# A change to a kernel

A Trainium2 kernel in raw Bass. Each change is traced through the code before it is run; then its result is given, and at the end why.

## The inputs

From the reference program:

~~~python
D_MODEL = 1024
BATCH = 1
SEQ = 256
DEPTH = 2
LRU_WIDTH = D_MODEL // 2
LRU_HEADS = 8
LRU_HEAD_DIM = LRU_WIDTH // LRU_HEADS
CONV_WIDTH = 4
LRU_C = 8.0
RWKV_WIDTH = D_MODEL // 2
RWKV_HEAD_DIM = 64
RWKV_HEADS = RWKV_WIDTH // RWKV_HEAD_DIM
DECAY_LORA = 64
AAA_LORA = 64
GATE_LORA = 128
RWKV_IN = 3 * RWKV_WIDTH + DECAY_LORA + AAA_LORA + GATE_LORA
EVEN_IN = 2 * LRU_WIDTH + RWKV_IN
GN_EPS = 64e-5
DIFF_HEAD_DIM = 64
DIFF_HEADS = D_MODEL // (2 * DIFF_HEAD_DIM)
DIFF_V_DIM = 2 * DIFF_HEAD_DIM
QKV_DIM = 2 * DIFF_HEADS * 2 * DIFF_HEAD_DIM + DIFF_HEADS * DIFF_V_DIM
ROPE_DIM = DIFF_HEAD_DIM // 4
ROPE_THETA = 500000.0
Q_BLOCK = 128
FFN_DIM = 2816
N_EXPERTS = 8
TOP_K = 2
EXPERT_DIM = 3584
RMS_EPS = 1e-6
F32 = jnp.float32
HEAD_DIM = 64
H_MLA = 8
H_MOBA = 8
MLA_WIDTH = H_MLA * HEAD_DIM
MOBA_WIDTH = H_MOBA * HEAD_DIM
D_MIX = MLA_WIDTH + MOBA_WIDTH
Q_LORA = 256
KV_LORA = 128
NOPE_DIM = 64
ROPE_DIM_2 = 32
V_DIM = HEAD_DIM
QK_DIM = NOPE_DIM + ROPE_DIM_2
def setup_inputs(seed=0):
    out = dict(first_inputs(seed))
    for name, value in second_inputs(seed + 1).items():
        if name != "x":
            out[name + "_2"] = value
    return out
def setup_inputs(seed=0):
    import zlib
    import numpy as np
    out = dict(_drawn_inputs(seed))
    spreads = {}
    factors = {'e_gate_a_b': 8.0,
     'e_gate_x_b': 8.0,
     'e_k_k': 5.003,
     'e_k_a': 2.867,
     'e_gn_w': 3.784,
     'e_gn_b': 3.861,
     'o_k_norm': 3.204,
     'o_lambda_q1': 2.719,
     'o_subln': 4.035,
     'norm_g_2': 8.0,
     'b_ada_2': 8.0,
     'mla_q_norm_g_2': 8.0,
     'mla_w_uq_2': 2.847,
     'mla_kv_norm_g_2': 8.0,
     'mla_q_g_2': 8.0,
     'mla_k_g_2': 8.0,
     'moba_q_g_2': 8.0,
     'moba_k_g_2': 8.0,
     'rel_bias_2': 4.944}
    for name, (base, spread) in spreads.items():
        noise = np.random.default_rng([zlib.crc32(name.encode()), seed]).standard_normal(out[name].shape)
        drawn = base * np.exp(spread * noise) if base else spread * noise
        out[name] = __import__('jax').numpy.asarray(drawn.astype(out[name].dtype))
    for name, factor in factors.items():
        out[name] = (out[name] * factor).astype(out[name].dtype)
    return out
~~~

## The kernel

This version passes the check below. Parts that the changes do not touch are left out, as marked.

~~~python
import math
from contextlib import ExitStack
import numpy as np
import concourse.bass as bass
from concourse import mybir
F32 = mybir.dt.float32
F32R = mybir.dt.float32r
I32 = mybir.dt.int32
U32 = mybir.dt.uint32
ALU = mybir.AluOpType
ACT = mybir.ActivationFunctionType
AX = mybir.AxisListType.X
P = 128
T = 256
TT = T // P
D = 1024
KD = D // P
# ... lines 18 to 37 left out
HEAD_PAIR = (2048, 0)
BASE_PAIRS = [(4096, 6144), (8192, 10240)]
FIRST_PAIRS = [(IN_BIG + 9728, IN_BIG + 11776), (IN_BIG + 13824, IN_BIG + 15872)]
FFN_PAIRS = [(IN_BIG, IN_BIG + 2048), (IN_BIG + 4096, IN_BIG + 6144)]
QKV_PAIRS = [(IN_BIG + 16384, IN_BIG + 18432), (IN_BIG + 20480, IN_BIG + 22528)]
# ... lines 43 to 107 left out
        self.bank = []
        self.index = {}
    def add(self, name, who, bank=None):
# ... lines 111 to 114 left out
        earlier = [j for j in range(i) if self.bank[j] == self.bank[i]]
# ... lines 116 to 121 left out
FFN_CHUNKS = [(0, FFN % BANK)] + [(FFN % BANK + c * BANK, BANK) for c in range(FFN // BANK)]
LEVELS = (2, 4, 8, 16, 32)
ADA_W = 2048
# ... lines 125 to 130 left out
    add = plan.add
# ... lines 132 to 194 left out
    last = len(FFN_CHUNKS) - 1
# ... lines 196 to 325 left out
        self.before = []
# ... lines 327 to 352 left out
def make_halves(I):
    halves = Halves()
    base, qkv, head = BASE_PAIRS, QKV_PAIRS, HEAD_PAIR
# ... lines 356 to 376 left out
    for c in QKV_ORDER:
        halves.over_k(("qkv", c), I["o_w_qkv"][0], c * BANK, BANK, ("qkv", c, TT - 1))
    for j in range(2):
        for c in range(2):
            src = I["o_w_o"][0][j * W:(j + 1) * W, c * BANK:(c + 1) * BANK].rearrange("(k p) n -> p k n", p=P)
            halves.add(("w_o", c, j), [KD // 2, BANK], src, ("w_o", c, TT - 1) if j else None)
    z0, z1 = Z_PAIRS
    b0, b1 = base
    for l in range(DEPTH2):
# ... lines 386 to 397 left out
        for j in (1, 0):
            for c in range(2):
                src = I["w_out_2"][l][j * W:(j + 1) * W, c * BANK:(c + 1) * BANK].rearrange("(k p) n -> p k n", p=P)
                halves.add(("wo2", l, c, j), [KD // 2, BANK], src, None if j else ("w_out", l, c, TT - 1))
# ... lines 402 to 431 left out
class Chain:
    def __init__(self, eng, own):
        self.eng, self.own, self.made = eng, own, {}
    def __call__(self, instruction, to=None):
        sem = self.own if to is None else to
# ... lines 437 to 446 left out
def build(nc, I, consts, buckets, out):
# ... lines 448 to 450 left out
    with ctx:
# ... lines 452 to 465 left out
        XT = sb("XT", [P, KD, T])
        YT = sb("YT", [P, KD, T])
        BIAS = sb("BIAS", [P, NE, T])
        big_base = nc.sbuf_base
        assert xn_base % 8192 == 0 and xt_base % 8192 == 0 and big_base % 8192 == 0
# ... lines 471 to 473 left out
        ROUTER = sb("ROUTER", [P, KD, NE])
# ... lines 475 to 478 left out
        bank = ctx.enter_context(nc.psum_tensor("bank", [P, 8 * BANK], F32))
        banks = [bank[:, i * BANK:(i + 1) * BANK] for i in range(8)]
        def R(at, n):
            assert at + n <= 25930
            return BIG[:, 12288 + at:12288 + at + n]
        def cst(name):
            at, n = WHERE[name]
            return CST[:, at:at + n]
# ... lines 487 to 490 left out
        def small(n):
            small_at[0] += n
            assert small_at[0] <= 768
            return SM[:, small_at[0] - n:small_at[0]]
        IDENT = cst("ident")
        filled = sem("bank_filled")
# ... lines 497 to 505 left out
        ada_used = sem("ada_slot_used")
# ... lines 507 to 599 left out
        def fill(pe, name):
            i = PLAN.index[name]
            before = PLAN.emptied_before(i)
            if before is not None:
                pe.wait_ge(emptied[before[0]], before[1])
            return banks[PLAN.bank[i]]
# ... lines 606 to 681 left out
        ADAW = [R(10240 + ADA_W * i, ADA_W) for i in range(ADA_SLOTS)]
        ADAS = [R(16384, ADA_W), R(8192, ADA_W), R(14336, ADA_W)]
# ... lines 684 to 686 left out
        XGH = v3(split_part("expert_x_high", 12288 + 16384, 1024), KD)
        XGL = v3(split_part("expert_x_low", 12288 + 17408, 1024), KD)
# ... lines 689 to 699 left out
        XTH = v3(split_part("x_high", 0, 2048, xn_base), KD)
        XTL = v3(split_part("x_low", 0, 2048, xt_base), KD)
# ... lines 702 to 775 left out
        s_cc = small(KD)
        s_mod = small(48)
        s_gs = small(KD)
# ... lines 779 to 782 left out
        for c in range(EC + 1):
            for kind, c_ in (("G", c), ("Up", c), ("Dn", c - 1)):
# ... lines 785 to 788 left out
        assert N_SPLIT % E_SLOTS == 0
# ... lines 790 to 797 left out
        for c in range(EC + 1):
# ... lines 799 to 809 left out
            if c < EC:
                for h in range(halves_of(c)):
                    E_PLAN.add(("Up", c, h), "v")
# ... lines 813 to 819 left out
        def e_at(kind, c, j=None):
            return E_TILES.index((kind, c, last_of(c) if j is None else j))
# ... lines 822 to 862 left out
        def expert_loads(sp):
            wait_used(sp, halves.index["qkv", QKV_ORDER[5], 1])
# ... lines 865 to 887 left out
        def _(sp):
            sp.dma_start(X[:, :, :], I["x"][0].rearrange("(m p) d -> p m d", p=P)).then_inc(x_loaded, 16)
            sp.dma_start(CST[:, 0:P], consts[:, 0:P]).then_inc(ident_loaded, 16)
            for i, (name, dims, src, at) in enumerate(halves.rows):
                if name == ("G", 0, 0):
                    sp.wait_ge(yT_ready, 1)
                elif name == ("qkv", QKV_ORDER[2], 0):
                    sp.wait_ge(filled, PLAN.filled(("hT", len(FFN_CHUNKS) - 1, 1)))
                elif name == ("qkv", QKV_ORDER[2], 1):
# ... lines 897 to 908 left out
                if halves.before[i] is not None:
# ... lines 910 to 918 left out
        def _(pool):
# ... lines 920 to 943 left out
            assert len(loads) == N_SMALL
# ... lines 945 to 961 left out
            def modulation_weights(first, end):
                for q in range(first, end):
                    i, k = divmod(q, KD)
                    if q >= ADA_SLOTS:
                        pool.wait_ge(ada_used, q - ADA_SLOTS + 1)
                    for h in range(2):
                        l, n0 = divmod(i * ADA_W + h * 1024, 3 * D)
# ... lines 969 to 971 left out
            pool.wait_ge(filled, PLAN.filled(("Up", 0, 1)))
            modulation_weights(0, ADA * KD)
# ... lines 974 to 985 left out
        def _(pe):
            mm = nc.tensor.matmul
# ... lines 988 to 996 left out
            def x_scaled(n, tag):
                pe.wait_ge(rms_diag, n)
                for u in range(4):
                    b = fill(pe, (tag, "xT", u))
                    for k in range(2):
                        for m in range(TT):
                            d = 2 * u + k
                            last = mm(b[:, (2 * k + m) * P:(2 * k + m + 1) * P],
                                      X[:, m, d * P:(d + 1) * P], DIAG[:, m, :], start=True, stop=True)
                    last.then_inc(filled, 1)
            def product(name, lhs, w, n, kt):
                b = fill(pe, name)
# ... lines 1009 to 1017 stand in the diff
            def by_token(name, tile, n, ready=None, between=None):
                b = [fill(pe, name + (m,))[:, 0:n] for m in range(TT)]
                for j in range(2):
                    if ready is not None:
                        ready(j)
                    high, low = split_half(pe, tile + (j,))
                    for m in range(TT):
                        if (j, m) == (0, 1) and between is not None:
                            between()
                        t = slice(m * P, (m + 1) * P)
                        for k in range(4):
                            x = 4 * j + k
                            signal = (filled if j else first_half_used if m else None) if k == 3 else None
                            three_passes(b[m], XTH[:, x, t], high[:, k, :], XTL[:, x, t], low[:, k, :],
                                         x == 0, x == KD - 1, signal)
            def transposed(tag):
                return lambda j: wait_taken(pe, tag + (2 * j + 1,))
            def to_channels(name, units, src):
                for u in range(units):
                    b = fill(pe, name + (u,))
                    for rows, at, a in src(u):
                        last = nc.tensor.transpose(b[0:rows, at:at + P], a, IDENT)
                    last.then_inc(filled, 1)
            def mod_gate(l):
                for n in range(2):
                    b = fill(pe, ("mod_gate", l, n))
                    for j in range(4):
                        col = s_mod[:, 24 * l + 16 + 4 * n + j:24 * l + 17 + 4 * n + j]
                        last = mm(b[:, j * P:(j + 1) * P], col.broadcast_to([P, P]), IDENT, start=True, stop=True)
# ... lines 1047 to 1056 left out
            def w_in(c, j):
# ... lines 1058 to 1062 left out
                for u in units:
                    b = w_in_banks[u]
                    for i in range(2):
                        w = slice((2 * (u % 2) + i) * P, (2 * (u % 2) + i + 1) * P)
                        for k in range(4):
                            x = 4 * j + k
                            end = k == 3 and i == 1
                            signal = (filled if j else first_half_used if u == units[-1] else None) if end else None
                            three_passes(b[:, i * T:(i + 1) * T], high[:, k, w], XTH[:, x, :],
                                         low[:, k, w], XTL[:, x, :], x == 0 and i == 0, end and j == 1,
                                         signal, check=False)
            def lru_gates():
                pe.wait_ge(lru_w_loaded, 16 * 4)
                pe.wait_ge(conv_ready, 1)
                for u in range(4):
                    w = (GAW, GXW)[u // 2]
                    b = fill(pe, ("lru_gate", u))
                    for j in range(2):
                        c = 2 * (u % 2) + j
                        last = mm(b[:, j * T:(j + 1) * T], w[:, c, :], XC[:, c, :], start=True, stop=True)
                    last.then_inc(filled, 1)
            def loras():
                pe.wait_ge(small_loaded, 16 * N_SMALL)
                pe.wait_ge(lora_in, 2)
                for u in range(4):
# ... lines 1088 to 1090 left out
                    for j in range(2):
                        c = 2 * (u % 2) + j
                        last = mm(b[:, j * T:(j + 1) * T], WLA[rows, c * P:(c + 1) * P], src, start=True, stop=True)
                    last.then_inc(filled, 1)
            def gates_g():
                for u in range(2):
                    b = fill(pe, ("gate_g", u))
                    for j in range(2):
                        c = 2 * u + j
                        last = mm(b[:, j * T:(j + 1) * T], WG2[:, c * P:(c + 1) * P], SXG, start=True, stop=True)
                    last.then_inc(filled, 1)
            def key_sums():
# ... lines 1103 to 1105 left out
                for tt in range(TT):
                    for c in range(4):
                        at = 8 * tt + 2 * c
                        last = mm(b[:, at:at + 2], TMP[:, c, tt * P:(tt + 1) * P], cst("same_head")[:, 0:P:HALF],
                                  start=True, stop=True)
                last.then_inc(filled, 1)
            def key_norms():
                pe.wait_ge(key_roots, 1)
                for u in range(2):
                    b = fill(pe, ("key_norm", u))
                    for j in range(2):
                        for tt in range(TT):
                            at = (8 * tt + 2 * (2 * u + j)) * HALF
                            last = mm(b[:, j * T + tt * P:j * T + (tt + 1) * P], KX[:, at:at + P], IDENT,
                                      start=True, stop=True)
                    last.then_inc(filled, 1)
            def bonuses():
                pe.wait_ge(key_squares, 5)
                for u in range(2):
                    b = fill(pe, ("bonus", u))
                    for j in range(2):
                        last = mm(b[:, j * T:(j + 1) * T], cst("same_head"), TMP[:, 2 * u + j, :],
                                  start=True, stop=True)
                    last.then_inc(filled, 1)
            def rows_by_token(units):
                for u in units:
                    src = (KB, KT, PS[:, 8:12, :])[u // 2]
                    b = fill(pe, ("by_token", u))
# ... lines 1134 to 1155 left out
            def head_blocks(name, tt, lhs, rhs, n):
                b = [fill(pe, (name, tt, q)) for q in range(2)]
                for c in range(4):
                    for q in range(2):
                        for k in range(2):
                            r, t = slice(HALF * q, HALF * q + HALF), slice(tt * P + HALF * k, tt * P + HALF * k + HALF)
                            last = mm(b[q][HALF * k:HALF * k + HALF, c * n:(c + 1) * n], lhs(r, c, t), rhs(r, c, t),
# ... lines 1163 to 1174 left out
            for n, s in enumerate(LEVELS):
                for gr in range(4):
                    pe.wait_ge(inverse_in, 4 * n + gr + 1)
                    b = fill(pe, ("U", s, gr))
                    for i in range(4):
                        for r in chunks:
                            last = mm(b[r, i * HALF:(i + 1) * HALF], AM[r, 4 * gr + i, :], YI[r, 4 * gr + i, :],
                                      start=True, stop=True)
                    last.then_inc(filled, 1)
                for gr in range(4):
                    wait_taken(pe, ("U", s, gr))
                    for name in ("dY", "dX"):
# ... lines 1187 to 1189 left out
                        for i in range(4):
                            k = 4 * gr + i
                            lhs, rhs = (XI, UU) if name == "dY" else (UU, XI)
                            for r in chunks:
                                last = mm(b[r, i * HALF:(i + 1) * HALF], lhs[r, k, :], rhs[r, k, :],
# ... lines 1195 to 1197 left out
            mm(b[0:NE, 0:BIAS_ROW], s_relb[0:32, :], BUCK[0:32, :], start=True, stop=True).then_inc(filled, 1)
            def from_values(tt):
                for name, w in (("ZV", 0), ("OV", 1)):
                    b = fill(pe, (name, tt))
                    for h in range(8):
                        for r in chunks:
                            last = mm(b[r, h * 64:(h + 1) * 64], CB2[r, at_head(tt, h), w * HALF:(w + 1) * HALF],
# ... lines 1205 to 1208 left out
            for c in range(4):
# ... lines 1210 to 1212 left out
                def from_state(b, w, start, stop):
                    for p, q, ch, at in heads:
                        last = mm(b[q][r, p * HALF:(p + 1) * HALF], QR[ch, p, w, t0], ST[c % 2][ch, p, :],
# ... lines 1216 to 1228 left out
                for h, (p, q, ch, at) in enumerate(heads):
                    last = mm(b[r, at], YI[r, at_head(tt, h), :], z[r, at], start=h == 0, stop=h == 7,
# ... lines 1231 to 1235 left out
                if c < 3:
                    b = fill(pe, ("dS", c))
                    for p, q, ch, at in heads:
                        to = b[ch, p * HALF:(p + 1) * HALF]
                        mm(to, TMK[r, tt, at], SAN[r, at], start=True, stop=False, skip_group_check=True)
                        last = mm(to, TMT[r, tt, at], TMV[r, tt, at], start=False, stop=True, skip_group_check=True)
                    last.then_inc(filled, 1)
                for h, (p, q, ch, at) in enumerate(heads):
                    last = mm(out[q][r, p * HALF:(p + 1) * HALF], B1T[r, at_head(tt, h), :], SAN[r, at],
# ... lines 1245 to 1248 left out
            def w_out_half(c, j, between=None):
# ... lines 1250 to 1252 left out
                for m in range(TT):
                    if m and between is not None:
                        between()
                    t = slice(m * P, (m + 1) * P)
                    for k in range(4):
                        x = 4 * j + k
                        signal = (filled if j else first_half_used if m else None) if k == 3 else None
                        three_passes(w_out_banks[c][m], XTH[:, x, t], high[:, k, :], XTL[:, x, t], low[:, k, :],
                                     x == 0, x == KD - 1, signal)
# ... lines 1262 to 1276 left out
            w_out_half(0, 1)
            w_out_half(1, 1, first_columns_after_w_out)
            def second_columns(tag, row):
                wait_taken(pe, row)
                x_columns(tag, 1)
            def ffn_hidden(c):
                for m in range(TT):
                    b = fill(pe, ("hT", c, m))
                    wait_taken(pe, ("Up", c, m))
                    for k in range(FFN_CHUNKS[c][1] // P):
                        last = nc.tensor.transpose(b[:, k * P:(k + 1) * P], HH[:, m, k * P:(k + 1) * P], IDENT)
                    last.then_inc(filled, 1)
# ... lines 1289 to 1297 stand in the diff
                wait_taken(pe, ("hT", c, 1))
                high, low = split_half(pe, ("Dn", c, n))
                for m in range(TT):
                    if m and between is not None:
                        between()
                    for k in range(kt):
                        three_passes(b[m], HTH[c % 2][:, m, k, :], high[:, k, :], HTL[c % 2][:, m, k, :], low[:, k, :],
                                     k == 0, k == kt - 1, filled if k == kt - 1 else None)
            last_c = len(FFN_CHUNKS) - 1
            for c, (_, w) in enumerate(FFN_CHUNKS):
                by_token(("G", c), ("G", c), w, None if c else transposed(("ffn", "xT")),
                         None if c else lambda: second_columns("ffn", ("w_out", 1, 1)))
                if c:
                    ffn_hidden(c - 1)
                if c == last_c - 1:
                    modulation(0)
                by_token(("Up", c), ("Up", c), w)
                if c:
                    ffn_down(c - 1, 0)
                    if c == last_c:
                        ffn_hidden(c)
                        modulation(1)
                    ffn_down(c - 1, 1)
            ffn_down(last_c, 0)
            def first_columns():
                wait_taken(pe, ("Dn", last_c, 0, 1))
                x_columns("mix1", 0)
            ffn_down(last_c, 1, first_columns)
            for c in QKV_ORDER[:3]:
                by_token(("qkv", c), ("qkv", c), BANK, None if c else transposed(("mix1", "xT")),
                         None if c else lambda: second_columns("mix1", ("Dn", last_c, 1, 1)))
            open_banks = {}
            def unit(name, j, m, signal_half=True):
                if j == 0:
                    open_banks[name, m] = fill(pe, name + (m,))
                b = open_banks[name, m]
                high, low = split_half(pe, name + (j,))
                t = slice(m * P, (m + 1) * P)
                for k in range(4):
                    x = 4 * j + k
                    signal = (filled if j else first_half_used if m else None) if k == 3 else None
                    three_passes(b, XTH[:, x, t], high[:, k, :], XTL[:, x, t], low[:, k, :], x == 0, x == KD - 1, signal)
            def qkv_unit(n):
                c, j, m = QKV_UNITS[n]
                unit(("qkv", c), j, m)
            def heads_to_channels(hf):
                pe.wait_ge(diff_ready, hf + 1)
                for u in range(4 * hf, 4 * hf + 4):
                    b = fill(pe, ("qkT", u))
                    for j in range(2):
                        at = u % 4 // 2 * D + (4 * hf + u % 2 * 2 + j) * P
                        for m in range(TT):
                            last = nc.tensor.transpose(b[:, (2 * j + m) * P:(2 * j + m + 1) * P],
                                                       QKVB[:, m, at:at + P], IDENT)
                    last.then_inc(filled, 1)
                for u in (4 * hf + 2, 4 * hf + 3):
                    wait_taken(pe, ("qkT", u))
            def scores(u):
                qk = QKT[u // 4]
                b = [fill(pe, ("diff", "scores", u, c)) for c in range(2)]
                for m in range(TT):
                    w = (m + 1) * P
                    for c in range(2):
                        r = slice(64 * c, 64 * c + 64)
                        done = mm(b[c][:, m * P:m * P + w], qk[r, u % 4, m * P:(m + 1) * P], qk[r, 4 + u % 4, 0:w],
# ... lines 1363 to 1372 left out
            def values(u):
                wait_taken(pe, ("diff", "weightsT", u, 1))
                for m in range(TT):
                    b = fill(pe, ("diff", "values", u, m))
                    for c in range(2):
                        for k in range(m + 1):
                            last = mm(b[:, c * (P + 1):(c + 1) * (P + 1)], PT[:, u % 2, c, m + k, :], DIFF_V[k][:, u, :],
                                      start=k == 0, stop=k == m)
                    last.then_inc(filled, 1)
            def o_to_channels(units):
                pe.wait_ge(o_scaled, units[0] // 2 + 1)
                for u in units:
                    b = fill(pe, ("oT", u))
                    for j in range(2):
                        for m in range(TT):
# ... lines 1388 to 1395 stand in the diff
            scores(0)
            scores(1)
            for n in range(8, 12):
                qkv_unit(n)
            heads_to_channels(1)
            for u in range(UNITS + 1):
                if u < UNITS - 2:
                    scores(u + 2)
# ... lines 1404 to 1410 left out
            for c, j, m in W_O_UNITS:
                unit(("w_o", c), j, m)
            wait_taken(pe, ("mod", 2))
# ... lines 1414 to 1416 left out
            unit(("w_o", 0), 1, 0)
            unit(("w_o", 0), 1, 1)
            unit(("w_o", 1), 1, 0)
            wait_taken(pe, ("w_o", 0, 1))
            x_columns("moe", 0)
            unit(("w_o", 1), 1, 1)
# ... lines 1423 to 1427 left out
            def routed(m, ks):
                for k in ks:
                    last = mm(logits[:, m * NE:(m + 1) * NE], XT[:, k, m * P:(m + 1) * P], ROUTER[:, k, :],
                              start=(m, k) == (0, 0), stop=(m, k) == (TT - 1, KD - 1), skip_group_check=True)
# ... lines 1432 to 1439 left out
            routed(0, range(4, KD))
            routed(1, range(4, KD)).then_inc(filled, 1)
            b = fill(pe, "places")
            pe.wait_ge(choices, 1)
            for at, parts in ((0, (("before", 0),)), (NE, (("ones", 0), ("before", 1))),
                              (2 * NE, (("ones", 0), ("ones", 1)))):
                for i, (a, m) in enumerate(parts):
                    last = mm(b[:, at:at + NE], cst(a), s_mask[:, m, :], start=i == 0, stop=i == len(parts) - 1)
# ... lines 1448 to 1450 left out
            def gathered(it, b_of):
                for u in range(2):
                    b = b_of(u)
                    for k in range(4):
                        d = 4 * u + k
                        for m in range(TT):
                            last = mm(b[:, k * P:(k + 1) * P], XN[:, m, d * P:(d + 1) * P], PSEL[:, m, :],
                                      start=m == 0, stop=m == TT - 1)
                    last.then_inc(m_filled, 1)
            def scattered(it):
                for n in range(2):
                    for m in range(TT):
                        b = e_fill(pe, it, ("Y", m, n))
                        pe.wait_ge(ye_low, it * 2 + (n + 1))
                        mm(b, E_PT[:, m, :], YEH[:, n, :], start=True, stop=False)
                        mm(b, E_PT[:, m, :], YEL[:, n, :], start=False, stop=True).then_inc(m_filled, 1)
# ... lines 1467 to 1469 left out
            def item(it, first=False):
# ... lines 1471 to 1475 left out
                def expert_product(kind, c):
# ... lines 1477 to 1480 left out
                    for j in range(last_of(c) + 1):
                        high, low = e_split_tile((kind, c, j))
                        kk = 2048 // E_CHUNKS[c]
                        for h in range(hs):
                            for k in range(kk):
                                x = kk * j + k
                                signal = None
                                if k == kk - 1:
                                    signal = m_filled if j == last_of(c) else m_first if h == hs - 1 else None
                                n = slice(h * BANK, (h + 1) * BANK)
                                three_passes(b[h], XGH[:, x, :], high[:, k, n], XGL[:, x, :], low[:, k, n],
                                             x == 0, x == KD - 1, signal)
                def expert_down(c, tiles):
                    e_wait_taken(pe, it, ("hT", c, halves_of(c) - 1))
                    for j in tiles:
                        high, low = e_split_tile(("Dn", c, j))
                        for n in range(2):
                            for k in range(2):
                                x = 2 * j + k
                                cols = slice(n * BANK, (n + 1) * BANK)
                                three_passes(banks[E_BANKS + n][:, :],
# ... lines 1502 to 1505 left out
                def expert_hidden(c):
                    for h in range(halves_of(c)):
                        b = e_fill(pe, it, ("hT", c, h))
                        e_wait_taken(pe, it, ("Up", c, h))
# ... lines 1510 to 1512 left out
                for c in range(EC):
# ... lines 1514 to 1526 left out
                    expert_product("Up", c)
# ... lines 1528 to 1545 left out
            for l in range(DEPTH2):
                x_scaled(2 + l, ("h", l))
                def z_chunk(c, ready=None):
                    by_token(("z", l, c), ("z", l, c), HEAD0 if c == 0 else BANK, ready)
# ... lines 1550 to 1561 left out
                def scores(u):
                    g = u % 4
                    b = [fill(pe, ("pair", l, "scores", u, c)) for c in range(2)]
                    for m in range(TT):
                        q = slice(m * P, (m + 1) * P)
                        w = (m + 1) * P
                        for c in range(2):
# ... lines 1569 to 1573 left out
                            done = mm(b[c][:, m * P:m * P + w], queries, keys, start=True, stop=True)
# ... lines 1575 to 1584 left out
                def values(u):
# ... lines 1586 to 1588 left out
                    for m in range(TT):
                        for c in range(2):
                            h = 2 * g + c
                            at = (2 * m + c) * 65
                            for k in range(m + 1):
                                v_ = MOBA_V[k][:, h, :] if u < 4 else KV[:, k, h * P + 63:(h + 1) * P]
                                last = mm(b[:, at:at + 65], PT2[:, u % 2, c, m + k, :], v_, start=k == 0, stop=k == m)
# ... lines 1596 to 1606 left out
                def out_product(c, j):
                    high, low = split_half(pe, ("wo2", l, c, j))
                    for m in range(TT):
# ... lines 1610 to 1612 left out
                        for k in range(4):
                            x = 4 * j + k
                            signal = (first_half_used if m else None) if j else filled
                            three_passes(out_banks[c, m], XTH[:, x, t], high[:, k, :], XTL[:, x, t], low[:, k, :],
                                         x == 4, x == 3, signal if k == 3 else None)
# ... lines 1618 to 1663 left out
        def _(v):
# ... lines 1665 to 1693 left out
            def x_out(tag, gain=None, shift=None, units=range(4)):
                for u in units:
# ... lines 1696 to 1698 left out
                    if gain is None:
                        d2 = slice(2 * u, 2 * u + 2)
                        V(tt_(XTL[:, d2, :], b.rearrange("p (g t) -> p g t", g=2), XTH[:, d2, :].bitcast(F32), SUB), ev)
                        continue
                    for k in range(2):
# ... lines 1704 to 1706 left out
                        if shift is None:
                            V(stt(XTL[:, i, :], src, gain(i), XTH[:, i, :].bitcast(F32), MUL, SUB), to)
                        else:
                            V(ts(XT[:, i, :], src, gain(i), shift(i), MUL, ADD))
                            V(tt_(XTL[:, i, :], XT[:, i, :], XTH[:, i, :].bitcast(F32), SUB), to)
# ... lines 1712 to 1744 left out
            def rotations():
# ... lines 1746 to 1748 left out
                for i, (at, w, f) in enumerate(((0, 8, "freq1"), (8, 8, "freq1"), (16, 16, "freq2"), (32, 16, "freq2"))):
                    V(ts(s_ang[:, at:at + w], cst(f), s_posf[:, i:i + 1], None, MUL))
# ... lines 1751 to 1791 left out
            def decay_sums():
                wait_taken(v, ("lora", 3))
                for c in range(4):
                    V(d.tensor_tensor_scan(CW[:, c, :], cst("restart"), TMP[:, c, :], 0.0, MUL, ADD),
# ... lines 1796 to 1866 left out
            for tt in range(TT):
                take(v, ("AB", tt, 1))
                x = bank[:, 4 * tt * BANK:(4 * tt + 2) * BANK].rearrange("p (i w t) -> p i w t", w=2, t=HALF)
                V(tt_(YI[:, blocks_of(tt), :], x[:, :, 0, :], bc(cst("join1_up"), 1, [P, 8, HALF]), MUL))
                V.twice(tt_(B1T[:, blocks_of(tt), :], x[:, :, 1, :], bc(cst("until_chunk"), 1, [P, 8, HALF]), MUL), ev)
# ... lines 1872 to 1874 left out
            def join(s, gr):
                q = slice(4 * gr, 4 * gr + 4)
                V(tt_(AM[:, q, :], AL[:, q, :], bc(cst(f"join{s}"), 1, [P, 4, HALF]), MUL), inverse_in)
            for tt in range(TT):
# ... lines 1879 to 1881 left out
                after = cst("after_chunk").unsqueeze(1).unsqueeze(1).broadcast_to([P, 2, 4, HALF])
                V.twice(tt_(AL[:, q, :].rearrange("p (q c) t -> p q c t", q=2),
                            x.rearrange("p q (c t) -> p q c t", c=4), after, MUL), ev)
                V(tt_(XI[:, q, :], AL[:, q, :], bc(cst("join1"), 1, [P, 8, HALF]), MUL))
                V(tt_(XI[:, q, :], bc(cst("ident_chunk"), 1, [P, 8, HALF]), XI[:, q, :], SUB))
                V(tt_(YI[:, q, :], bc(cst("ident_chunk"), 1, [P, 8, HALF]), YI[:, q, :], SUB))
# ... lines 1888 to 1906 left out
            def y_lows(c):
                x_lows[0] += 1
                v.wait_ge(x_high, x_lows[0])
                V(tt_(XTL[:, c:c + 4, :], YT[:, c:c + 4, :], XTH[:, c:c + 4, :].bitcast(F32), SUB), y_low)
# ... lines 1911 to 1987 left out
            V(tt_(BIAS[:, :, :], BIAS[:, :, :], bc(cst("future"), 1, [P, NE, T]), ADD))
            ada_done = [0]
            def ada(n):
                for q in range(ada_done[0], ada_done[0] + n):
                    i, k = divmod(q, KD)
                    w_ = ADAW[q % ADA_SLOTS]
                    v.wait_ge(ada_loaded[q % ADA_SLOTS], 32 * (q // ADA_SLOTS + 1))
                    if k == 0:
                        v.wait_ge(c_silu, 1)
                        V(ts(ADAS[i], w_, s_cc[:, 0:1], None, MUL), ada_used)
                    else:
                        V(stt(ADAS[i], w_, s_cc[:, k:k + 1], ADAS[i], MUL, ADD), ada_used)
                    ada_done[0] = q + 1
            def modulation(i):
                n = ADA_W // P
                V(tt_(s_mod[:, n * i:n * i + n], take(v, ("mod", i))[:, 0:n], prms("b_ada_2", n, n * i), ADD), ev)
            def hidden_low(c):
                kt = FFN_CHUNKS[c][1] // P
                for m in range(TT):
                    b = take(v, ("hT", c, m))[:, 0:kt * P].rearrange("p (k s) -> p k s", s=P)
                    x_lows[0] += 1
                    v.wait_ge(x_high, x_lows[0])
                    V(tt_(HTL[c % 2][:, m, 0:kt, :], b, HTH[c % 2][:, m, 0:kt, :].bitcast(F32), SUB), ev)
            def down(c, n):
                for m in range(TT):
                    x = X[:, m, n * BANK:(n + 1) * BANK]
                    V(tt_(x, x, take(v, ("Dn", c, n, m)), ADD), ev)
            last_c = len(FFN_CHUNKS) - 1
            for c, (_, w) in enumerate(FFN_CHUNKS):
                low(2)
                if c:
                    hidden_low(c - 1)
                else:
                    v.wait_ge(inverse_rms, 2)
                if c == last_c - 1:
                    modulation(0)
                if c:
                    ada(1)
                low()
                if c:
                    ada(1)
                for m in range(TT):
                    b = take(v, ("Up", c, m))
                    wait_taken(v, ("G", c, m))
                    V(stt(HH[:, m, 0:w], b[:, 0:w], s_rs[1][:, m:m + 1], SIL[:, m, 0:w], MUL, MUL), ev)
                low()
                if c:
                    down(c - 1, 0)
                    if c == last_c:
                        hidden_low(c)
                        modulation(1)
                    low()
                    ada(1)
                    down(c - 1, 1)
                    low()
                    ada(1 if c == 1 else 2)
            down(last_c, 0)
            low()
            x1 = X[:, 0, BANK:]
            V(tt_(x1, x1, take(v, ("Dn", last_c, 1, 0)), ADD), ev)
            x_out(("mix1", "xT"), lambda i: prm("o_ln_mix", i), units=(0, 1))
            x1 = X[:, 1, BANK:]
            V(tt_(x1, x1, take(v, ("Dn", last_c, 1, 1)), ADD), ev)
            low()
            x_out(("mix1", "xT"), lambda i: prm("o_ln_mix", i), units=(2, 3))
# ... lines 2053 to 2056 left out
            def tile(n):
                order = [("qkv", c, j) for c in QKV_ORDER for j in range(2)]
# ... lines 2059 to 2066 left out
            def qkv_out(c):
                b = take(v, ("qkv", c, 1))
# ... lines 2069 to 2075 left out
            def sums(hf, q):
# ... lines 2077 to 2100 left out
            future = cst("future")[:, P:].unsqueeze(1).unsqueeze(1).broadcast_to([P, 2, 2, P])
# ... lines 2102 to 2139 left out
            sums(0, 0)
# ... lines 2141 to 2144 left out
            sums(0, 1)
# ... lines 2146 to 2149 left out
            modulation(2)
            heads_out(0)
            for i in range(6):
# ... lines 2153 to 2157 left out
                if i == 3:
                    sums(1, 0)
# ... lines 2160 to 2162 left out
            sums(1, 1)
# ... lines 2164 to 2206 left out
            V(d.tensor_copy(s_item[:, 0:NE], cst("count8")))
# ... lines 2208 to 2225 left out
            for k in range(2):
                V(tt_(s_oh[:, k], bc(cst("count8"), 1, shape), bc(s_ixf[:, :, k], 2, shape), ALU.is_equal))
# ... lines 2228 to 2230 left out
            def selected(column):
                for m in range(TT):
                    ts(PSEL[:, m, :], cst("count128"), 1.0, column(m), ADD, ALU.is_equal).then_inc(m_places, 1)
# ... lines 2234 to 2238 left out
            V(d.tensor_tensor_scan(s_rank, cst("ones")[:, 0:NE], s_over, 0.0, MUL, ADD))
# ... lines 2240 to 2252 left out
            V(tt_(PICK, bc(s_rank, 1, one), bc(cst("count8")[:, 0:extra], 2, one), ALU.is_equal))
            V(tt_(PICK, PICK, bc(s_over, 1, one), MUL))
            V(tt_(PICKED, PICK, bc(cst("count8"), 1, one), MUL))
# ... lines 2256 to 2283 left out
            def item(it, low_through, first=False):
# ... lines 2285 to 2293 left out
                for c in range(EC):
# ... lines 2295 to 2306 left out
                    low_through(e_at("Up", c) + 3)
                    for h in range(halves_of(c)):
                        b = e_take(v, it, ("Up", c, h))
# ... lines 2310 to 2486 left out
        def _(act):
# ... lines 2488 to 2494 left out
            def x_out(tag, gain=None, shift=None, units=range(4)):
                for u in units:
                    b = take(act, tag + (u,))
                    if gain is None:
                        A(f(XTH[:, 2 * u:2 * u + 2, :], b.rearrange("p (g t) -> p g t", g=2), ACT.Copy), x_high)
                        continue
                    for k in range(2):
                        i = 2 * u + k
                        A(f(XTH[:, i, :], b[:, k * T:(k + 1) * T], ACT.Copy if shift is None else ACT.Identity,
                            bias=0.0 if shift is None else shift(i), scale=gain(i)), x_high if k else None)
# ... lines 2505 to 2517 left out
            def root(n, ready, to, a):
                act.wait_ge(ready, n)
# ... lines 2520 to 2543 left out
            def token_rows(u):
                A(f((TMK, TMT, TMV)[u // 2][:, u % 2, :], take(act, ("by_token", u)), ACT.Copy), ea)
# ... lines 2546 to 2585 left out
            A(f(s_cc, PRM[:, PARAM_AT["c_2"]:PARAM_AT["c_2"] + KD], ACT.Silu), c_silu)
# ... lines 2587 to 2612 left out
            for c in range(4):
# ... lines 2614 to 2621 left out
                if c == 1:
                    act.wait_ge(lru_done, 1)
                    A(f(XTH[:, 0:4, :], YT[:, 0:4, :], ACT.Copy), x_high)
# ... lines 2625 to 2627 left out
            A(f(XTH[:, 4:8, :], YT[:, 4:8, :], ACT.Copy), x_high)
# ... lines 2629 to 2640 left out
            def hidden_high(c):
                kt = FFN_CHUNKS[c][1] // P
                for m in range(TT):
                    b = take(act, ("hT", c, m))[:, 0:kt * P].rearrange("p (k s) -> p k s", s=P)
                    A(f(HTH[c % 2][:, m, 0:kt, :], b, ACT.Copy), x_high)
            last_c = len(FFN_CHUNKS) - 1
            for c, (_, w) in enumerate(FFN_CHUNKS):
# ... lines 2648 to 2650 left out
                for m in range(TT):
                    b = take(act, ("G", c, m))
                    if c:
                        wait_taken(act, ("Up", c - 1, m))
# ... lines 2655 to 2658 left out
                if c < last_c:
                    high(2)
            hidden_high(last_c)
            high(3)
            x_out(("mix1", "xT"), lambda i: prm("o_ln_mix", i), units=(0, 1))
            wait_taken(act, ("Dn", last_c, 0, 1))
            x_squares(2, 0)
            high()
            wait_taken(act, ("Dn", last_c, 1, 1))
# ... lines 2668 to 2682 left out
            def head_squares(hf, q):
                c = 2 * q + hf
                wait_taken(act, ("qkv", c, 1))
# ... lines 2686 to 2796 left out
            def item(it, high_through, first=False):
# ... lines 2798 to 2804 left out
                for c in range(EC):
# ... lines 2806 to 2809 left out
                    for h in range(halves_of(c)):
                        b = e_take(act, it, ("G", c, h))
                        if c:
                            e_wait_taken(act, it, ("Up", c - 1, h))
# ... lines 2814 to 2960 left out
~~~

## The check

Each version is built for the chip and then run in the instruction-level simulator with its race detector on. The run must end, and the outputs must be finite and agree with the reference within bounds. A version can fail by a data race, a semaphore race, a deadlock, NaN or inf, wrong values, a read of memory that it has not written, or a refusal by the build. The simulator fills memory that was never written with NaN and refuses most reads of bytes that still belong to an earlier tile. The race detector takes semaphore waits and drains, with what follows from them, as order. Queue order serves between TensorE's matmuls and transposes, except in the row-tile case below; on another engine it does not order a compute instruction's write after an earlier compute instruction's read, whatever the distance. It also counts as data races, when nothing orders them, two engines on one PSUM bank and 32-partition quadrant, reads included; two matmuls from different row tiles of one tiling mode into one bank and quadrant; and two Pool instructions in which different Q7 cores both read or both write the same 16 partitions, the cores being counted from each operand's start partition. A wait on an engine's compute instruction covers its earlier compute instructions. Most reads of SBUF or PSUM bytes last written under another tensor's name are refused, padding included.

## Change 1, to the kernel above

~~~diff
--- before.py
+++ after.py
@@ -1009,9 +1009,18 @@
                 for k in range(kt):
                     last = mm(b[:, 0:n], lhs(k), w[:, k, :], start=k == 0, stop=k == kt - 1)
                 last.then_inc(filled, 1)
+            sums_left = []
+            def modulation_sum():
+                if sums_left:
+                    i, b, j = sums_left.pop(0)
+                    last = mm(b[:, j:j + 1], ADAS[i][:, j * P:(j + 1) * P], cst("ones")[:, 0:1], start=True, stop=True)
+                    if j == ADA_W // P - 1:
+                        last.then_inc(filled, 1)
             def three_passes(b, high_l, high_r, low_l, low_r, start, stop, signal=None, check=True):
                 mm(b, high_l, high_r, start=start, stop=False, skip_group_check=not check)
+                modulation_sum()
                 mm(b, low_l, high_r, start=False, stop=False, skip_group_check=not check)
+                modulation_sum()
                 last = mm(b, high_l, low_r, start=False, stop=stop, skip_group_check=not check)
                 if signal is not None:
                     last.then_inc(signal, 1)
@@ -1289,9 +1298,11 @@
             def modulation(i):
                 pe.wait_ge(ada_used, KD * (i + 1))
                 b = fill(pe, ("mod", i))
-                for j in range(ADA_W // P):
-                    last = mm(b[:, j:j + 1], ADAS[i][:, j * P:(j + 1) * P], cst("ones")[:, 0:1], start=True, stop=True)
-                last.then_inc(filled, 1)
+                assert not sums_left
+                sums_left.extend((i, b, j) for j in range(ADA_W // P))
+            def modulation_sums_done():
+                while sums_left:
+                    modulation_sum()
             def ffn_down(c, n, between=None):
                 kt = FFN_CHUNKS[c][1] // P
                 b = [fill(pe, ("Dn", c, n, m)) for m in range(TT)]
@@ -1388,8 +1399,9 @@
                             last = nc.tensor.transpose(b[:, (2 * j + m) * P:(2 * j + m + 1) * P],
                                                        OA[:, m, (2 * u + j) * P:(2 * u + j + 1) * P], IDENT)
                     last.then_inc(filled, 1)
+            modulation(2)
             qkv_unit(0)
-            modulation(2)
+            modulation_sums_done()
             heads_to_channels(0)
             for n in range(1, 8):
                 qkv_unit(n)
~~~

### Trace

1. The hunks in order:
 - Hunk 1 adds the list `sums_left` and `modulation_sum()`. Each call emits one matmul into column j of the "mod" bank. It reads `ADAS[i]` and `cst("ones")`, and the column j == 15 increments `filled`. `three_passes` now calls it twice, after its first and second matmul.
 - Hunk 2 makes `modulation(i)` wait on `ada_used` and fill the bank as before, but only queue sixteen entries. It adds `modulation_sums_done()`.
 - Hunk 3 moves `modulation(2)` ahead of `qkv_unit(0)` and drains the list after it.
 - No plan row, no Vector code and no Scalar code is altered.

2. Sizes. `ADA_W // P` = 2048/128 = 16 sums per modulation. FFN is 2816 and BANK is 512, so `FFN_CHUNKS` is one chunk of 256 and five of 512. That gives c = 0..5 and `last_c` = 5. Each `three_passes` carries two sums, so eight `three_passes` drain one modulation.

3. Operands of the moved matmul. The expression `mm(b[:, j:j + 1], ADAS[i][:, j * P:(j + 1) * P], cst("ones")[:, 0:1], ...)` is unchanged: 128 partitions in, one column out, fp32. It sits between passes of an open group. By the Trainium skill's PSUM page, `start=True` clears bits over one whole 2 KiB bank on the written quadrants. Could that clear the open product's bits? Only if both shared a bank. `fill` waits for the earlier holder of a bank to be emptied, so two live names have separate banks. Within the mod bank each sum writes its own column with start and stop, and nothing accumulates, so repeated clearing does no harm. This closes.

4. `modulation(0)`, called at c = 4 just before `by_token(("Up", 4), ...)`. `pe.wait_ge(ada_used, 8)`: the Vector `ada` calls give 4 at c = 1, 9 after c = 2 and 14 after c = 3, so it is met. `by_token` runs j = 0, m = 0 with four `three_passes` (sums 0..7), then j = 0, m = 1 with four (sums 8..15). The sixteenth sum increments `filled` in the last `three_passes` of j = 0.
 In j = 0 the product's own signal is `first_half_used` (only at m = 1), not `filled`. So `filled` goes mod 0, then ("Up",4,0), then ("Up",4,1), the same order as before the change. The count closes.

5. Does Vector's `modulation(0)` now wait on something that Vector itself supplies later? Mod 0 completes only after PE has the split of Up 4, half 0. Number the halves of this stage: G0, Up0, then G, Up and Dn of c-1 per chunk. G4 is 23 and 24; Up4 half 0 is 25. Let L be the number of lows made before the loop (those lines are left out). Vector has made L + 4 + 18 + 2 = L + 24 by its `modulation(0)`. In the passing code `take(v, ("Up", 0, m))` comes after L + 3 lows and needs 4, so L is at least 1 and half 25 is available. No cycle here.

6. `modulation(1)`, called at c = 5 after `ffn_down(4, 0)` and `ffn_hidden(5)`, just before `ffn_down(4, 1)`. The wait is `ada_used` >= 16; after c = 4 Vector has made 19. It closes. Then `ffn_down(4, 1)` has kt = 512/128 = 4:
 - m = 0, k = 0..3: sums 0..7. At k = 3 the signal is `filled if k == kt - 1 else None`, so ("Dn",4,1,0) increments `filled` after only eight sums.
 - m = 1, k = 0..3: sums 8..15. Sum 15 comes after the second matmul of k = 3 and increments `filled`; the third matmul then increments `filled` for ("Dn",4,1,1).

7. Is this order the one the waits assume? In the unchanged code the sequence was hT(5,0), hT(5,1), mod 1, Dn(4,1,0), Dn(4,1,1), each one increment of the single semaphore `filled`. `PLAN.filled(name)` is a fixed count built by the plan, which the diff leaves alone. If mod 1's value is N, then Dn(4,1,0) has N+1 and Dn(4,1,1) N+2. The new sequence brings N by Dn(4,1,0), N+1 by mod 1 and N+2 by Dn(4,1,1).

8. Consequence for the reader. Vector does `tt_(s_mod[:, n * i:n * i + n], take(v, ("mod", i))[:, 0:n], ...)` with n = 16, released at `filled` >= N. That value now comes with the end of Dn(4,1,0), when only columns 0..7 of the mod bank have been written. TensorE still has the writes of columns 8..15 ahead, and no wait of PE on Vector stands between m = 0 and m = 1 here, since `between` is None for this call. Vector's read of all sixteen columns and TensorE's writes to that bank are therefore unordered. The PSUM page also makes a TensorE write and a VectorE read in one bank and quadrant a collision, and columns 8..15 overlap outright. The finding is a data race.

9. Could it be a semaphore race instead? All the increments of `filled` come from TensorE, and the page on that engine states that matmuls complete in program order. Which increment brings N is thus fixed; it is simply the wrong one. The wait for Dn(4,1,0) at N+1 comes later than its own data and is harmless.

10. Could a deadlock come first? PE needs half 34 (Dn(4,1)) before any sum of mod 1. Vector has made L + 4 + 24 + 4 = L + 32 lows when it reaches `modulation(1)`, and makes the next one only afterwards. With L = 1 the two would block each other; with L = 2 half 34 is ready. The left-out lines decide L. The printed pattern favours 2: with L = 2 each `low()` stands right after the take that frees the half two before it (after Up1, half 10 follows half 8; after `down(0, 0)`, half 11 follows half 9). With L = 2 the run reaches the race.

11. `modulation(2)` before `qkv_unit(0)`. `ada_used` reaches 24 at the end of c = 5 on Vector, which meets the wait. One unit has four `three_passes`, so eight sums are spread and `modulation_sums_done()` issues the other eight. `QKV_UNITS` is left out; if its first unit is j = 0, m = 0, it signals nothing and the `filled` order is kept. The list is empty at each new `modulation`: step 4 drains sixteen, step 6 exactly sixteen, so `assert not sums_left` holds.

12. Weighing. The certain fault is the swapped order of `filled` at `ffn_down(4, 1)`: mod 1 is read while half its columns are still to be written. A hang is possible only under a low lead of one, which the printed pattern speaks against. Wrong values in `s_mod` would follow, but the race detector meets the unordered access first. The forecast is a data race on the PSUM bank of ("mod", 1).

Verdict before the run: it fails with a data race (chance of passing: 4 in 100).

### Result

The version failed with a data race.

~~~text
PsumBankConflict: PSUM bank conflict (core 0): DVE READ(bank) and the earlier PE WRITE(bank) both use PSUM bank 4, partitions 0-31, and nothing orders them: the earlier instruction is PE instruction #2364 and engine DVE is only synchronized with PE instructions through #2347.
Prior Instruction I-3654 :  PE Matmult out=[dt.float32@bank_set+2062:[[4096, 128], [1, 1]]] in=[dt.float32@CST_set+640:[[1888, 128], [1, 1]], dt.float32@BIG_set+22272:[[38218, 128], [1, 128]]] start_tensor_calc=True stop_tensor_calc=True tile_size=(128, 128) tile_position=(0, 0) 
Current Instruction I-8569 : DVE TensorTensor wait:S[bank_filled]>=197 out=[dt.float32@SM_set+663:[[768, 128], [1, 16]]] in=[dt.float32@bank_set+2048:[[4096, 128], [1, 16]], dt.float32@PRM_set+154:[[196, 128], [1, 16]]] op=AluOpType.add  update:S[bank_emptied_by_vector]++1
~~~

## Trying a fix

Step 7 found it. PE #2364 writes column 14 of "mod" 1 (2062 - 2048, from BIG 20480 + 1792), while DVE's wait at 197 was met by #2347, which ended ("Dn", 4, 1, 0). The remaining sums must precede any product's increment of `filled`.

~~~diff
--- before.py
+++ after.py
@@ -1022,4 +1022,6 @@
                 mm(b, low_l, high_r, start=False, stop=False, skip_group_check=not check)
                 modulation_sum()
+                while signal is filled and sums_left:
+                    modulation_sum()
                 last = mm(b, high_l, low_r, start=False, stop=stop, skip_group_check=not check)
                 if signal is not None:
~~~

Sums 0 to 7 stay spread over m = 0; 8 to 15 now precede its last pass, so mod 1 increments `filled` before ("Dn", 4, 1, 0). The failing run met 197 through that product, so half 34 was ready without Vector passing mod 1: no deadlock there. Mod 0 is already drained between first-half passes. The remaining risk is mod 2's earlier fill, in code the run had not reached. Chance of passing: 90 in 100.

The patched version passed the check.

The pass confirms that the order of `filled` at `ffn_down(4, 1)` was the fault and that the earlier fill of mod 2 is harmless in the simulator; the patched version was not run on a chip. The patch cures it. It gives up half of mod 1's spreading: columns 8 to 15 form one block before the third matmul of k = 3. Mod 0 and mod 2 keep their issue order, and no further place needs mending.

## Why change 1 failed

The deciding rule is from the code: one counting semaphore, `filled`, serves all the banks of `PLAN`, so increments must come in plan order. Before the change, `modulation(1)` issued all sixteen sums and mod 1's increment before `ffn_down(4, 1)` issued a matmul, and that protected Vector's read.

The Trainium skill's PSUM page says that a TensorE write with a VectorE read on one bank and quadrant raises `PSUM_COLLISION`, with wrong data. The failing version's read could be wrong on hardware where the two overlap, and also where it comes before columns 8 to 15 are written (not run).

The trace in hindsight. Steps 6 to 8 decided it and hold. One phrase of step 10, "each `low()`", is too wide: the `low()` between the two `ada(1)` calls does not stand right after a take that frees the half two before it.

Step 10's hang doubt rested on left-out lines. The failing run settles it: TensorE was already issuing half 34's matmuls while Vector was still at mod 1's read, so L is at least 2. Step 11 rested on the unprinted `QKV_UNITS`. The trace named no second fault, and the pass of the patched version shows none.

To carry over. When matmuls that end in a shared counting semaphore's increment are spread among other products, list every increment in the new issue order and compare it with the order that the fixed wait counts assume.
